# A change to a kernel

A Trainium2 kernel in Tile. Each change is traced through the code before it is run; then its result is given, and at the end why.

## The inputs

From the reference program:

~~~python
D_MODEL = 1024
BATCH = 1
SEQ = 512
DEPTH = 2
N_A_LAYERS = DEPTH // 2
N_B_LAYERS = DEPTH - N_A_LAYERS
N_HEADS = 16
HEAD_DIM = 64
N_KV_GROUPS = 4
HEADS_PER_GROUP = N_HEADS // N_KV_GROUPS
D_FF = 4 * D_MODEL
CONV_WIDTH = 3
CMP_BLOCK = 32
CMP_STRIDE = 16
SEL_BLOCK = 64
SEL_TOP_N = 16
WINDOW = 512
PHI_HIDDEN = 256
N_BUCKETS = 32
MAX_DISTANCE = 128
Q_BLOCK = 128
EPS = 1e-6
NEG_INF = -1e30
FORCED_SCORE = 1e9
kernel_name = "yoco_shortconv_nsa_hybrid"
_drawn_inputs = setup_inputs
def setup_inputs(seed: int = 0) -> dict:
    key = jax.random.key(seed)
    ks = jax.random.split(key, 22)
    f32 = jnp.float32
    D, H, G, dh = D_MODEL, N_HEADS, N_KV_GROUPS, HEAD_DIM
    def nrm(k, shape, scale):
        return jax.random.normal(k, shape, f32) * scale
    return {
        "x": nrm(ks[0], (BATCH, SEQ, D), 1.0),
        "rel_bias": nrm(ks[1], (N_BUCKETS, H), 0.5),
        "norm_mix": 1.0 + nrm(ks[2], (DEPTH, D), 0.1),
        "norm_mlp": 1.0 + nrm(ks[3], (DEPTH, D), 0.1),
        "mlp_w1": nrm(ks[4], (DEPTH, D, D_FF), D ** -0.5),
        "mlp_w2": nrm(ks[5], (DEPTH, D_FF, D), 0.5 * D_FF ** -0.5),
        "a_w_in": nrm(ks[6], (N_A_LAYERS, D, 3 * D), D ** -0.5),
        "a_conv_w": nrm(ks[7], (N_A_LAYERS, CONV_WIDTH, D), CONV_WIDTH ** -0.5),
        "a_w_out": nrm(ks[8], (N_A_LAYERS, D, D), D ** -0.5),
        "kv_norm": 1.0 + nrm(ks[9], (D,), 0.1),
        "w_kv": nrm(ks[10], (D, 6 * G * dh), D ** -0.5),
        "cmp_pe_k": nrm(ks[11], (CMP_BLOCK, dh), 0.1),
        "cmp_pe_v": nrm(ks[12], (CMP_BLOCK, dh), 0.1),
        "phi_k_w1": nrm(ks[13], (CMP_BLOCK * dh, PHI_HIDDEN), (CMP_BLOCK * dh) ** -0.5),
        "phi_k_w2": nrm(ks[14], (PHI_HIDDEN, dh), PHI_HIDDEN ** -0.5),
        "phi_v_w1": nrm(ks[15], (CMP_BLOCK * dh, PHI_HIDDEN), (CMP_BLOCK * dh) ** -0.5),
        "phi_v_w2": nrm(ks[16], (PHI_HIDDEN, dh), PHI_HIDDEN ** -0.5),
        "b_w_qg": nrm(ks[17], (N_B_LAYERS, D, H * dh + 3 * H), D ** -0.5),
        "b_w_o": nrm(ks[18], (N_B_LAYERS, H * dh, D), (H * dh) ** -0.5),
        "final_norm": 1.0 + nrm(ks[19], (D,), 0.1),
    }
def setup_inputs(seed=0):
    import zlib
    import numpy as np
    out = dict(_drawn_inputs(seed))
    spreads = {}
    factors = {'kv_norm': 3.348, 'cmp_pe_k': 8.0, 'cmp_pe_v': 3.63}
    for name, (base, spread) in spreads.items():
        noise = np.random.default_rng([zlib.crc32(name.encode()), seed]).standard_normal(out[name].shape)
        drawn = base * np.exp(spread * noise) if base else spread * noise
        out[name] = __import__('jax').numpy.asarray(drawn.astype(out[name].dtype))
    for name, factor in factors.items():
        out[name] = (out[name] * factor).astype(out[name].dtype)
    return out
~~~

## The kernel

This version passes the check below. Parts that the changes do not touch are left out, as marked.

~~~python
import math
from contextlib import ExitStack
import numpy as np
import concourse.bass as bass
import concourse.tile as tile
from concourse import mybir
from concourse._compat import with_exitstack
F32 = mybir.dt.float32
F16 = mybir.dt.float16
AF = mybir.ActivationFunctionType
OP = mybir.AluOpType
PSUM = bass.MemoryType.PSUM
DRAM = bass.MemoryType.DRAM
S, D, F, H, G, DH = 512, 1024, 4096, 16, 4, 64
EPS = 1e-6
SW = 256.0
# ... lines 17 to 19 left out
SR = 16.0
SQ = 64.0
SK = 4.0
SP = 1024.0
SV = 16.0
SO = 16.0
SL = SQ * SK
# ... lines 27 to 37 left out
def body(ctx, tc, x, rel_bias, norm_mix, norm_mlp, mlp_w1, mlp_w2, a_w_in, a_conv_w, a_w_out,
         kv_norm, w_kv, cmp_pe_k, cmp_pe_v, phi_k_w1, phi_k_w2, phi_v_w1, phi_v_w2,
         b_w_qg, b_w_o, final_norm, ident_c, onehot_c, out):
    nc = tc.nc
    PE, ACT, DVE, POOL = nc.tensor, nc.scalar, nc.vector, nc.gpsimd
# ... lines 43 to 46 left out
    psum = ctx.enter_context(pool("psum", space=PSUM))
    dram = ctx.enter_context(pool("dram", space=DRAM))
    turn = [0]
    def bank(tag, shape=(128, 512)):
        n = {"a": 2, "b": 2, "c": 2, "d": 1, "e": 1}[tag]
        return psum.tile(list(shape), F32, name=tag, bufs=n)
    def acc():
        turn[0] += 1
        return bank("aabbcc"[turn[0] % 6])
    pieces = []
    def cols(w, c0, n, scale, k0=0, kn=8):
        pieces.append((w[k0 * 128:(k0 + kn) * 128, c0:c0 + n].rearrange("(c p) n -> p c n", p=128),
                       (kn, n), scale))
    def up_pair(w, m):
        v = w.rearrange("(c p) (j m n) -> p c j m n", p=128, j=2, n=128)
        for k in (0, 4):
            pieces.append((v[:, k:k + 4, :, m, :], (4, 256), SW))
    def down_blocks(w, p, half):
        v = w.rearrange("(j c p) n -> c p j n", j=2, p=128)
        for c in range(8 * half, 8 * half + 8, 2):
            pieces.append(([v[c + k, :, :, p * 256:(p + 1) * 256] for k in range(2)], None, SW2))
# ... lines 68 to 73 left out
    def block(w, c0, scale=SW, k0=0, kn=8):
        for k in range(k0, k0 + kn, 4):
            cols(w, c0, 256, scale, k, 4)
    v = a_w_in[0].rearrange("(c p) (s n) -> c p s n", p=128, s=3)
    for c in range(8):
        pieces.append((v[c, :, :, 0:256], (3, 256), SW))
    for p in range(1, 4):
        for part in (1, 2, 0):
            block(a_w_in[0], part * D + p * 256)
# ... lines 83 to 100 stand in the diff
            cols(b_w_o[0], p * 256, 256, SW, 2 * g, 4)
    mlp_pieces(1)
    NS, NW, AHEAD, PIECE = 3, 4, 2, 1024
    NS2, NW2, AHEAD2, PIECE2 = 3, 4, 3, 2048
    W_SUMS = ((OP.add, 4, 0, 2), (OP.subtract, 5, 4, 1), (OP.subtract, 6, 1, 0), (OP.subtract, 7, 3, 5))
    R_SUMS = ((OP.subtract, 4, 0, 1), (OP.subtract, 5, 2, 4), (OP.subtract, 6, 2, 0), (OP.subtract, 7, 3, 5))
    PRODUCTS = ((1, 1), (3, 3), (5, 5), (6, 6), (4, 4), (7, 2), (2, 7))
    staged, ready = {}, {}
    pos = {"dma": 0, "cv": 0, "use": 0}
    def blocked(i):
        return pieces[i][1] is None
    def load_piece():
# ... lines 113 to 115 left out
        src, shape, _ = pieces[i]
        if shape is None:
            t = wk[0].tile([128, PIECE2], F32, name="wst2", bufs=NS2)
            for k, u in enumerate(src):
                nc.sync.dma_start(t[:, k * PIECE:k * PIECE + 512].rearrange("p (j n) -> p j n", j=2), u)
        else:
            t = wpool.tile([128, PIECE], F32, name="wst", bufs=NS)
            a, n = shape
            v = t[:, :a * n].rearrange("p (a n) -> p a n", a=a)
            if len(src.shape) == 4:
                v = v.rearrange("p a (j n) -> p a j n", j=2)
                for j in range(2):
                    nc.sync.dma_start(v[:, :, j], src[:, :, j])
            else:
                nc.sync.dma_start(v, src)
        staged[i] = t
        pos["dma"] += 1
    def convert_piece(step=1024):
# ... lines 134 to 136 left out
        _, shape, sc = pieces[i]
        t = staged.pop(i)
        pos["cv"] += 1
        if shape is None:
# ... lines 141 to 143 left out
            hi, lo = (wk[0].tile([128, 2, 7, 128], F16, name=n, bufs=NW2) for n in ("whi2", "wlo2"))
# ... lines 145 to 148 left out
        else:
            a, n = shape
            hi = wpool.tile([128, PIECE], F16, name="whi", bufs=NW)
            lo = wpool.tile([128, PIECE], F16, name="wlo", bufs=NW)
# ... lines 153 to 168 left out
        while i not in ready:
# ... lines 170 to 176 left out
        for _ in gen:
# ... lines 178 to 180 left out
    ones = const.tile([128, 1], F32, name="ones")
    DVE.memset(ones, 1.0)
    zero = const.tile([128, 1], F32, name="zero")
# ... lines 184 to 189 left out
        for _ in range(n):
# ... lines 191 to 194 left out
    ident = const.tile([128, 128], F32, name="ident")
# ... lines 196 to 205 left out
    def load_x(c0, c1):
        hs = slice(c0 * 128, c1 * 128)
# ... lines 208 to 222 left out
    X = const.tile([128, 8, S], F32, name="X")
    vec = const.tile([128, 64], F32, name="vec")
    pv = bank("e")
# ... lines 226 to 229 left out
    def new_split(p, name, bufs=1):
        return tuple(p.tile([128, 8, S], F16, name=name + e, bufs=bufs) for e in "hl")
# ... lines 232 to 239 left out
        ACT.activation(r, ss, AF.Sqrt, bias=eps, scale=1.0 / D)
# ... lines 241 to 244 left out
        DVE.tensor_tensor(t, r, r, op=OP.mult)
        DVE.tensor_tensor(t, t, a, op=OP.mult)
        DVE.scalar_tensor_tensor(r, t, 1.5, r, op0=OP.add, op1=OP.mult)
# ... lines 248 to 255 left out
        ACT.activation(t, p, AF.Copy, scale=scale)
        return t
    class SumSq:
        def __init__(self):
            self.acc = work.tile([128, S], F32, name="ssacc", bufs=1)
            self.n = 0
        def add(self, src):
            if self.n == 0:
                ACT.activation(self.acc, src, AF.Square)
            else:
                q = work.tile([128, S], F32, name="sq", bufs=1)
                ACT.activation(q, src, AF.Square)
                DVE.tensor_tensor(self.acc, self.acc, q, op=OP.add)
            self.n += 1
# ... lines 270 to 275 left out
        PE.matmul(ps, w[0], xs[0], start=start, stop=False)
        PE.matmul(ps, w[0], xs[1], start=False, stop=False)
        PE.matmul(ps, w[1], xs[0], start=False, stop=stop)
    def pair(xs, ps, kn=8, mid=None):
# ... lines 280 to 289 left out
    def ftile(name, bufs=2, n=S):
        return wk[0].tile([128, n], F32, name=name, bufs=bufs)
    def split_to(hi, lo, src, scale=1.0):
        ACT.activation(hi, src, AF.Copy, scale=scale)
        if scale == 1.0:
            DVE.tensor_tensor(lo, src, hi, op=OP.subtract)
        else:
            DVE.scalar_tensor_tensor(lo, src, scale, hi, op0=OP.mult, op1=OP.subtract)
    xs = new_split(wk[0], "x0")
    def x_chunk(c):
        p = bank("de"[c % 2])
        for t in range(4):
            last = PE.transpose(p[:, t * 128:(t + 1) * 128], xt[t][:, c * 128:(c + 1) * 128], ident)
# ... lines 303 to 315 left out
    for p in range(4):
        pc, pu, pb = [], [], []
        if p == 0:
            for dst in (pc, pu, pb):
                dst += [acc(), acc()]
            def first_pairs(dst, w, c):
                part = 1 if dst is pc else 2 if dst is pu else 0
# ... lines 323 to 355 left out
        for dst in (pc, pu, pb):
# ... lines 357 to 392 left out
    for p in range(4):
        po = [acc(), acc()]
# ... lines 395 to 404 left out
    def mlp_up(xs, ss, rh, half, rb):
        turn[0] = 1
        for p in range(8):
            ph = [acc(), acc()]
# ... lines 409 to 424 left out
    def combine(p, acc7, done):
        sc = 1.0 / (SR * SW2)
# ... lines 427 to 429 left out
        both = X[:, 2 * p:2 * p + 2, n2]
# ... lines 431 to 433 left out
        ACT.activation(p1, P1, AF.Copy, scale=sc)
# ... lines 435 to 444 left out
        E.tensor_tensor(both, both, wv, op=OP.add)
# ... lines 446 to 450 left out
    def mlp_down(rh, done, mid=None, last=None):
# ... lines 452 to 484 left out
    def first_half(hp, xs, ss):
        rh = tuple(hp.tile([128, 8, 7, 256], F16, name=n) for n in ("rh", "rl"))
# ... lines 487 to 491 left out
    with pool("hidden_a") as hp:
# ... lines 493 to 496 left out
        def done_a(p):
            for m in range(2):
                ss.add(X[:, 2 * p + m])
            for m in range(2):
                yield
                split_gain(xkv, 2 * p + m, X[:, 2 * p + m], "kv")
        mlp_down(rh, done_a)
    with pool("attn") as ap:
        wk[0] = ap
        xq = new_split(ap, "xq")
        for c in range(8):
            split_gain(xq, c, X[:, c], "mix1")
        KD = ap.tile([128, 2, 2, G, S], F16, name="KD")
        VT = ap.tile([128, 4, 2, 512], F16, name="VT")
        GT = ap.tile([128, 4, 48], F32, name="GT")
        KC = ap.tile([128, 2, G, 32], F16, name="KC")
        VC = ap.tile([128, 2, G, 4, 64], F16, name="VC")
        Qs = {}
        TG, TC = {}, {}
# ... lines 516 to 518 left out
        hmask = const.tile([128, 4], F32, name="hmask")
        DVE.memset(hmask, 0.0)
        for h in range(4):
            DVE.memset(hmask[32 * h:32 * h + 32, h:h + 1], SV / (SR * SW))
        ot = None
        def load_T(g):
            t = ap.tile([128, 4, TW], F32, name="T", bufs=2)
# ... lines 526 to 534 stand in the diff
            nonlocal rbk, rbq, rtok
            r = ss.r
            pr = broadcast_rows(r)
            rbk = row_tile(pr, SK / (SW * SX))
            rbq = row_tile(pr, SQ / 8.0 / (SW * SX))
            rtok = ap.tile([128, 2, 4], F32, name="rtok")
            DVE.tensor_scalar(rtok[:, 0], r, SV / (SW * SX), None, op0=OP.mult)
            DVE.tensor_scalar(rtok[:, 1], r, 1.0 / (SW * SX), None, op0=OP.mult)
        def scaled(ps, rb):
            t = ftile("at_s", 3)
# ... lines 545 to 550 stand in the diff
            po = [abank(), abank()]
            for half in range(2):
                w = next_piece()
                cv = ahead_fine()
                for c in range(4):
                    if mid and (half, c) == (1, 1):
                        mid()
                    for m in range(2):
                        k = 4 * half + c
# ... lines 560 to 566 stand in the diff
            while pos["cv"] < min(pos["use"] + AHEAD, len(pieces)):
                yield from convert_piece(512)
        def keys(br):
            po = yield from gated_pair(xkv, ss.rstd if rbk is None else None)
            if rbk is None:
                rows_after_first()
            for m in range(2):
                t = scaled(po[m], rbk)
                for s in range(2):
                    g, r = 2 * m + s, slice(64 * s, 64 * s + 64)
                    o = slice(64 - 64 * s, 128 - 64 * s)
                    ACT.activation(KD[r, br, 0, g], t[r], AF.Copy)
                    ACT.activation(KD[o, br, 0, g], t[r], AF.Copy)
                    DVE.tensor_tensor(KD[r, br, 1, g], t[r], KD[r, br, 0, g], op=OP.subtract)
                    DVE.tensor_tensor(KD[o, br, 1, g], t[r], KD[r, br, 0, g], op=OP.subtract)
                yield
        def values(br):
            ws = [next_piece(), next_piece()]
            cv = ahead_fine()
            b0, b1 = abank(), abank()
            ps = [b0[:, 0:256], b0[:, 256:512], b1[:, 0:256], b1[:, 256:512]]
            for t in range(4):
                for c in range(8):
                    lx = [u[:, c, t * 128:(t + 1) * 128] for u in xkv]
                    w = ws[c // 4]
                    PE.matmul(ps[t], lx[0], w[0][:, c % 4], start=c == 0, stop=False)
# ... lines 593 to 599 stand in the diff
                lo = VT[:, t, 1, br * 256:br * 256 + 256]
                ACT.activation(hi, ps[t], AF.Copy, scale=rtok[:, 0, t:t + 1])
                DVE.scalar_tensor_tensor(lo, ps[t], rtok[:, 0, t:t + 1], hi, op0=OP.mult, op1=OP.subtract)
            yield
        def gates():
            w = next_piece()
            pg = abank()
            for t in range(4):
                for c in range(8):
                    lx = [u[:, c, t * 128:(t + 1) * 128] for u in xq]
                    o = pg[:, t * 48:(t + 1) * 48]
                    PE.matmul(o, lx[0], w[0][:, c], start=c == 0, stop=False)
                    PE.matmul(o, lx[0], w[1][:, c], start=False, stop=False)
                    PE.matmul(o, lx[1], w[0][:, c], start=False, stop=c == 7)
                yield
            for t in range(4):
                ACT.activation(GT[:, t], pg[:, t * 48:(t + 1) * 48], AF.Sigmoid, bias=zero, scale=rtok[:, 1, t:t + 1])
            DVE.tensor_scalar(GT, GT, SO / (SP * SV), None, op0=OP.mult)
            gc = GT[:, 0].rearrange("p (h b) -> p h b", b=3)[:, :, 0]
            DVE.tensor_scalar(gc, gc, any_, None, op0=OP.mult)
# ... lines 620 to 626 stand in the diff
                    h, r = 2 * m + s, slice(64 * s, 64 * s + 64)
                    o = slice(64 - 64 * s, 128 - 64 * s)
                    ACT.activation(q[r, h], t[r], AF.Copy)
                    POOL.tensor_tensor(q[o, h], t[r], q[r, h], op=OP.subtract)
                yield
            Qs[g] = q
        def raw(which):
            po = yield from gated_pair(xkv)
            kr = ap.tile([128, 2, 8, S], F16, name="big", bufs=1)
            DVE.memset(kr[:, :, 4], 0.0)
            DVE.memset(kr[64:128, :, 0:4, S - 1:S], 0.0)
            for half in range(2):
                at = slice(half, S, 64)
                split_to(kr[:, 0, 4, at], kr[:, 1, 4, at], pet[:, which, 8 * half:8 * half + 8], SK)
            for m in range(2):
                t = ftile("at_s", 3)
# ... lines 643 to 649 stand in the diff
                    nc.sync.dma_start(kr[0:64, :, g, :], hl[r])
                    nc.sync.dma_start(kr[64:128, :, g, 0:S - 32], hl[r, :, 32:S])
                    nc.sync.dma_start(kr[64:128, :, g, S - 32:S - 1], hl[r, :, 1:32])
                yield
            KRs[which] = kr
        KRs = {}
        def phi(which):
            kr = KRs[which]
            ph = [bank("a"), bank("a")]
            for quarter in range(4):
                w = next_piece()
                cv = ahead_fine()
                for c in range(4):
                    cc = 4 * quarter + c
                    at = 64 * (cc % 8) + cc // 8
                    rhs = [kr[:, hl, 0:5, at:at + 31] for hl in range(2)]
                    for m in range(2):
# ... lines 667 to 688 stand in the diff
                        DVE.tensor_copy(w2[i][:, :, d], w[i])
                for m in range(2):
                    mm3(pk[:, 0:128], [u[:, m].rearrange("p a b -> p (a b)") for u in w2],
                        [hs[:, m, i].rearrange("p g j -> p (g j)") for i in range(2)], m == 0, m == 1)
# ... lines 693 to 700 stand in the diff
                for g in range(4):
                    o = pv[:, g * 64:(g + 1) * 64]
                    for m in range(2):
                        lh = [hd[:, m, i, g].rearrange("p h n -> p (h n)") for i in range(2)]
                        PE.matmul(o, lh[0], w[0][:, m], start=m == 0, stop=False)
# ... lines 706 to 712 stand in the diff
                yield
            drain(ahead())
        done = set()
        oT = {}
        ss2 = SumSq()
        xm = None
        def out_proj(g):
            for p in range(4):
                w = next_piece()
                cv = ahead_fine()
                po = [abank(), abank()]
                for c in range(4):
                    for m in range(2):
# ... lines 726 to 732 stand in the diff
                        ss2.add(X[:, 2 * p + m])
                if g == 2:
                    for m in range(2):
                        split_gain(xm, 2 * p + m, X[:, 2 * p + m], "mlp1")
                drain(cv)
# ... lines 738 to 945 stand in the diff
        lead_in[0] = True
        xm = new_split(work, "xs")
        drain(out_proj(2))
    xs = xm
    ss = ss2
    with pool("hidden_b") as hp:
# ... lines 952 to 955 left out
        fng = [work.tile([128, S], F32, name="rb", bufs=3) for _ in range(2)]
        for half in range(2):
            nc.gpsimd.dma_start(fng[half], bass.AP(tensor=final_norm.tensor, offset=final_norm.offset + half * S,
                                                   ap=[[0, 128], [1, S]]))
# ... lines 960 to 963 left out
        def square(v, t, k):
            junk = hp.tile([128, 2, S], F32, name="ml_t", bufs=1)[:, 0, 0:v.shape[1]]
            ACT.activation(junk, v, AF.Square, accum_out=ssf[:, t, k:k + 1])
        def turn_tokens(ps, t, tiles):
            for m, ch in enumerate(tiles):
                PE.transpose(ps[:, m * 128:(m + 1) * 128], X[:, ch, t * 128:(t + 1) * 128], ident)
        def token_major(p, h, tag):
            ps = bank(tag)
            for i in range(2):
                turn_tokens(ps[:, i * 256:(i + 1) * 256], 2 * h + i, (2 * p, 2 * p + 1))
            for i in range(2):
# ... lines 975 to 977 left out
                ACT.activation(o, v, AF.Copy)
                POOL.tensor_tensor(o, o, gains(p), op=OP.mult)
# ... lines 980 to 983 left out
        def done_b(p):
            yield
# ... lines 986 to 1001 left out
        def last_b(acc7, product):
            sc = 1.0 / (SR * SW2)
# ... lines 1004 to 1010 left out
            both = X[:, 6:8, n2]
# ... lines 1012 to 1051 left out
def kernel(**inputs):
# ... lines 1053 to 1059 left out
    for name in _INS + list(consts):
        a = np.ascontiguousarray(consts[name] if name in consts else inputs[name])
        key = name + "_dram"
        arrays[key] = a
        args.append(nc.dram_tensor(key, a.shape, _mybir.dt.from_np(a.dtype), kind="ExternalInput").ap())
    for i, (shape, dt) in enumerate(_OUTS):
        args.append(nc.dram_tensor(f"out_{i}_dram", shape, getattr(_mybir.dt, dt), kind="ExternalOutput").ap())
# ... lines 1067 to 1070 left out
~~~

## The check

Each version is built for the chip and then run in the instruction-level simulator with its race detector on. The run must end, and the outputs must be finite and agree with the reference within bounds. A version can fail by a data race, a semaphore race, a deadlock, NaN or inf, wrong values, a read of memory that it has not written, or a refusal by the build. The simulator fills memory that was never written with NaN and refuses most reads of bytes that still belong to an earlier tile. Tile gives a tile its slot at its first write; tiles of one tag take their slots in the order in which the code first writes them, while other ready work may be reordered; a deadlock over slots is found when the kernel is built.

## Change 1, to the kernel above

~~~diff
--- before.py
+++ after.py
@@ -83,18 +83,20 @@
     for p in range(4):
         block(a_w_out[0], p * 256)
     mlp_pieces(0)
-    for part in (2, 4, 3, 5):
-        block(w_kv, part * 256)
+    block(w_kv, 512)
+    block(b_w_qg[0], 0)
     cols(b_w_qg[0], 1024, 48, SW)
-    block(b_w_qg[0], 0)
+    block(w_kv, 768)
+    block(b_w_qg[0], 256)
+    block(w_kv, 1024)
+    block(w_kv, 1280)
+    block(b_w_qg[0], 512)
     block(w_kv, 0)
-    block(b_w_qg[0], 256)
     block(phi_k_w1, 0, SW, 0, 16)
     cols(phi_k_w2, 0, 64, SW, 0, 2)
     block(w_kv, 256)
     block(phi_v_w1, 0, SW, 0, 16)
     cols(phi_v_w2, 0, 64, SW, 0, 2)
-    block(b_w_qg[0], 512)
     block(b_w_qg[0], 768)
     for g in range(0, 4, 2):
         for p in range(4):
@@ -526,9 +528,9 @@
             nc.scalar.dma_start(t, bass.AP(tensor=ext_d.tensor, offset=ext_d.offset + 4 * g * EXT,
                                            ap=[[1, 128], [EXT, 4], [1, TW]]))
             TG[g] = t
-            c = ap.tile([128, 4, 32], F32, name="Tc", bufs=4)
-            DVE.tensor_copy(c, t[:, :, 0:512:16])
-            TC[g] = c
+            if g % 2 == 0:
+                TC[g // 2] = ap.tile([128, 2, 4, 32], F32, name="Tc", bufs=2)
+            DVE.tensor_copy(TC[g // 2][:, g % 2], t[:, :, 0:512:16])
         load_T(0)
         rbk = rbq = rtok = None
         def rows_after_first():
@@ -545,6 +547,10 @@
             DVE.tensor_tensor(t, ps, rb, op=OP.mult)
             return t
         lead_in = [True]
+        oturn = [0]
+        def obank():
+            oturn[0] += 1
+            return bank("de"[oturn[0] % 2])
         def abank():
             return acc() if lead_in[0] else bank("a")
         def gated_pair(xs, mid=None):
@@ -560,7 +566,7 @@
                         mm3(po[m], [u[:, c, m * 128:(m + 1) * 128] for u in w], [u[:, k] for u in xs],
                             k == 0, k == 7)
                         next(cv, None)
-                        yield
+                        yield 0.65
                 drain(cv)
             return po
         def ahead_fine():
@@ -593,7 +599,7 @@
                     PE.matmul(ps[t], lx[0], w[1][:, c % 4], start=False, stop=False)
                     PE.matmul(ps[t], lx[1], w[0][:, c % 4], start=False, stop=c == 7)
                     next(cv, None)
-                    yield
+                    yield 0.33
             drain(cv)
             for t in range(4):
                 hi = VT[:, t, 0, br * 256:br * 256 + 256]
@@ -620,7 +626,7 @@
             yield
         def queries(g):
             po = yield from gated_pair(xq)
-            q = ap.tile([128, 4, S], F16, name="Q", bufs=3)
+            q = ap.tile([128, 4, S], F16, name="Q", bufs=4)
             for m in range(2):
                 t = scaled(po[m], rbq)
                 for s in range(2):
@@ -643,7 +649,7 @@
                 by_stride = lambda a: a.rearrange("p (b r) -> p r b", r=16)
                 DVE.tensor_tensor(t.rearrange("p (r b) -> p r b", r=16), by_stride(po[m]), by_stride(rbk),
                                   op=OP.mult)
-                hl = ap.tile([128, 2, S], F16, name="kr_hl", bufs=1)
+                hl = ap.tile([128, 4, S], F16, name="kr_hl", bufs=1)[:, 0:2]
                 split_to(hl[:, 0], hl[:, 1], t)
                 for s in range(2):
                     g, r = 2 * m + s, slice(64 * s, 64 * s + 64)
@@ -667,22 +673,25 @@
                         o = ph[m][:, 0:155].rearrange("p (g j) -> p g j", g=5)
                         mm3(o, [u[:, c, m * 128:(m + 1) * 128] for u in w], rhs, cc == 0, cc == 15)
                         next(cv, None)
-                    yield
+                    yield 0.42
                 drain(cv)
             hs = ap.tile([128, 2, 2, G, 32], F16, name="phi_h", bufs=1)
             DVE.memset(hs[:, :, :, :, 31:32], 0.0)
             for m in range(2):
-                bcol = ap.tile([128, 1], F32, name="phi_b", bufs=2)
-                ACT.activation(bcol, ph[m][:, 124:125], AF.Copy, scale=1.0 / (SW * SK))
+                bias = ap.tile([128, 2], F32, name="phi_b", bufs=2)
+                ACT.activation(bias[:, 0:1], ph[m][:, 124:125], AF.Copy)
+                ACT.activation(bias[:, 1:2], ph[m][:, 124:125], AF.Copy, scale=0.5 / (SW * SK))
                 t = ap.tile([128, G, 31], F32, name="phi_t", bufs=2)
-                ACT.activation(t, ph[m][:, 0:124].rearrange("p (g j) -> p g j", g=4), AF.Silu,
-                               bias=bcol, scale=1.0 / (SW * SK))
-                split_to(hs[:, m, 0, :, 0:31], hs[:, m, 1, :, 0:31], t, SR)
+                v = ph[m][:, 0:124].rearrange("p (g j) -> p g j", g=4)
+                ACT.activation(t, v, AF.Tanh, bias=bias[:, 1:2], scale=0.5 / (SW * SK))
+                ACT.activation(t, t, AF.Identity, bias=ones)
+                DVE.scalar_tensor_tensor(t, v, bias[:, 0:1], t, op0=OP.add, op1=OP.mult)
+                split_to(hs[:, m, 0, :, 0:31], hs[:, m, 1, :, 0:31], t, 0.5 * SR / (SW * SK))
             for _ in range(4):
                 yield
             w = next_piece()
             if which == 0:
-                pk = bank("e")
+                pk = bank("c")
                 w2 = [ap.tile([128, 2, 2, 64], F16, name=f"phi_w2{i}") for i in range(2)]
                 for i in range(2):
                     for d in range(2):
@@ -693,8 +702,9 @@
                 split_to(KC[:, 0], KC[:, 1], pk[:, 0:128].rearrange("p (g j) -> p g j", g=4), SK / (SR * SW))
                 yield
             else:
-                pv = bank("e")
-                hd = ap.tile([128, 2, 2, G, 4, 32], F16, name="phi_hd")
+                pv = bank("c")
+                hd = ap.tile([128, 4, S], F16, name="kr_hl", bufs=1).rearrange(
+                    "p (m i) (g h n) -> p m i g h n", m=2, g=G, h=4)
                 for m in range(2):
                     for i in range(2):
                         DVE.tensor_copy(hd[:, m, i], hs[:, m, i][:, :, None, :].to_broadcast([128, G, 4, 32]))
@@ -706,7 +716,7 @@
                         PE.matmul(o, lh[0], w[1][:, m], start=False, stop=False)
                         PE.matmul(o, lh[1], w[0][:, m], start=False, stop=m == 1)
                 for g in range(4):
-                    t = ap.tile([128, 4, 64], F32, name="vc_t", bufs=1)
+                    t = ftile("at_s", 3)[:, 0:256].rearrange("p (h d) -> p h d", h=4)
                     DVE.tensor_tensor(t, pv[:, None, g * 64:(g + 1) * 64].to_broadcast([128, 4, 64]),
                                       hmask[:, :, None].to_broadcast([128, 4, 64]), op=OP.mult)
                     split_to(VC[:, 0, g], VC[:, 1, g], t)
@@ -726,7 +736,7 @@
                         mm3(po[m], [u[:, c, m * 128:(m + 1) * 128] for u in w], [u[:, 2 * g + c] for u in ot],
                             c == 0, c == 3)
                         next(cv, None)
-                        yield
+                        yield 0.65
                 for m in range(2):
                     residual_in(po[m], 2 * p + m, 1.0 / (SO * SW))
                     if g == 2:
@@ -738,208 +748,249 @@
         def marked(name, gen):
             yield from gen
             done.add(name)
-        for k in (marked("ks", keys(0)), marked("kw", keys(1)), values(0), values(1), gates(),
-                  marked("q0", queries(0))):
+        for k in (keys(0), marked("q0", queries(0)), gates()):
             drain(k)
         lead_in[0] = False
-        og = {}
-        parts = {}
-        def add_part(g, qb, t):
-            k = (g, qb)
-            if g not in og:
-                og[g] = ap.tile([128, 4, 256], F32, name="o", bufs=2)
-            if k not in parts:
-                parts[k] = 1
-                return og[g][:, qb], False
-            return og[g][:, qb], True
-        def finish(g, qb):
+        og, parts, keep = {}, {}, {}
+        def add_parts(g, n, qb, src, scale):
+            if (g // 2, qb) not in og:
+                og[g // 2, qb] = ap.tile([128, 2, 256], F32, name="o", bufs=6)
+            dst = og[g // 2, qb][:, g % 2:g % 2 + n].rearrange("p g (h d) -> p (g h) d", d=64)
+            nb, nh = src.shape[1], src.shape[2]
+            was = [parts.get((g + i, qb), 0) for i in range(n)]
+            assert n == 1 or len({w > 0 for w in was}) == 1
+            for i in range(n):
+                parts[g + i, qb] = was[i] + 1
+            flat = lambda u: u.rearrange("p b h d -> p (b h) d")
+            sc = scale[:, :, None].to_broadcast([128, nb * nh, 64])
+            if not was[0] and nb == 1:
+                DVE.tensor_tensor(dst, flat(src), sc, op=OP.mult)
+                return
+            t = ap.tile([128, 512], F32, name="o_t", bufs=1)[:, 0:nb * nh * 64].rearrange(
+                "p (b h d) -> p b h d", b=nb, d=64)
+            DVE.tensor_tensor(flat(t), flat(src), sc, op=OP.mult)
+            if not was[0]:
+                POOL.tensor_tensor(dst, t[:, 0], t[:, 1], op=OP.add)
+            else:
+                for b in range(nb):
+                    POOL.tensor_tensor(dst, dst, t[:, b], op=OP.add)
+        def all_parts(g):
+            return 3 if g < 2 else 2
+        def finish(g, n, qb):
             nonlocal ot
             if ot is None:
                 o16 = ap.tile([128, 2, 8, S], F16, name="big", bufs=1)
                 ot = (o16[:, 0], o16[:, 1])
             p = bank("c")
-            for i in range(2):
-                PE.transpose(p[:, i * 128:(i + 1) * 128], og[g][:, qb, i * 128:(i + 1) * 128], ident)
-            d = [u[:, 2 * g:2 * g + 2, qb * 128:(qb + 1) * 128] for u in ot]
-            split_to(d[0], d[1], p[:, 0:256].rearrange("p (i q) -> p i q", i=2))
-            if qb == 3:
-                done.add(f"o{g}")
-        class Item:
-            def need(self):
-                return []
-        obank = {}
-        class Full(Item):
-            def __init__(self, g, qb, br, h):
-                self.g, self.qb, self.br, self.h = g, qb, br, h
+            for j in range(n):
+                for i in range(2):
+                    PE.transpose(p[:, (2 * j + i) * 128:(2 * j + i + 1) * 128],
+                                 og[g // 2, qb][:, (g + j) % 2, i * 128:(i + 1) * 128], ident)
+            d = [u[:, 2 * g:2 * (g + n), qb * 128:(qb + 1) * 128] for u in ot]
+            split_to(d[0], d[1], p[:, 0:n * 256].rearrange("p (i q) -> p i q", i=2 * n))
+            for j in range(n):
+                finished[g + j] += 1
+            if finished[0] == finished[1] == 4:
+                done.add("o1")
+        finished = [0] * 4
+        class Full:
+            def __init__(self, g, qb, br, heads):
+                self.g, self.qb, self.br, self.heads = g, qb, br, heads
                 self.nb = qb + 1
                 self.nk = 128 * self.nb
+                self.w = self.nk * len(heads)
             def need(self):
-                return [f"q{self.g}"]
+                return [f"q{self.g}"] + (["k1"] if self.br else [])
+            def need3(self):
+                return [f"v{self.br}"]
+            def key(self):
+                return (self.g, self.qb, self.br if self.g < 2 else None)
             def st0(self):
-                g, qb, br, h, nk = self.g, self.qb, self.br, self.h, self.nk
-                if (g, qb) not in obank:
-                    obank[g, qb] = [None, ap.tile([128, 8], F32, name="l", bufs=3)]
-                l = obank[g, qb][1]
+                g, qb, br, nk = self.g, self.qb, self.br, self.nk
+                if self.key() not in keep:
+                    keep[self.key()] = [None, ap.tile([128, 8], F32, name="l", bufs=6)]
+                l = keep[self.key()][1]
                 s = bank("b")
-                q = Qs[g][:, h, qb * 128:(qb + 1) * 128]
-                PE.matmul(s[:, :nk], q, KD[:, br, 0, g, :nk], start=True, stop=False)
-                PE.matmul(s[:, :nk], q, KD[:, br, 1, g, :nk], start=False, stop=True)
+                for j, h in enumerate(self.heads):
+                    q = Qs[g][:, h, qb * 128:(qb + 1) * 128]
+                    o = s[:, j * nk:(j + 1) * nk]
+                    PE.matmul(o, q, KD[:, br, 0, g, :nk], start=True, stop=False)
+                    PE.matmul(o, q, KD[:, br, 1, g, :nk], start=False, stop=True)
                 lg = ftile("at_s", 3)
-                mn = ap.tile([128, 1], F32, name="at_m", bufs=3)
+                mn = ap.tile([128, 4], F32, name="at_m", bufs=3)
+                self.p = ftile("at_p", 3)
                 lo = 128 * qb + PAD
-                DVE.tensor_tensor_reduce(lg[:, :nk], s[:, :nk], TG[g][:, h, lo:lo - nk:-1], -1.0 / SL, 3e38,
-                                         OP.add, OP.min, mn)
-                self.p = ftile("at_p", 3)
-                ACT.activation(self.p[:, :nk], lg[:, :nk], AF.Exp, bias=mn, scale=-1.0,
-                               accum_out=l[:, br * 4 + h:br * 4 + h + 1])
+                for j, h in enumerate(self.heads):
+                    w = slice(j * nk, (j + 1) * nk)
+                    DVE.tensor_tensor_reduce(lg[:, w], s[:, w], TG[g][:, h, lo:lo - nk:-1], -1.0 / SL, 3e38,
+                                             OP.add, OP.min, mn[:, j:j + 1])
+                    ACT.activation(self.p[:, w], lg[:, w], AF.Exp, bias=mn[:, j:j + 1], scale=-1.0,
+                                   accum_out=l[:, br * 4 + h:br * 4 + h + 1])
             def st1(self):
                 pt = bank("c")
-                for b in range(self.nb):
+                for b in range(self.w // 128):
                     PE.transpose(pt[:, b * 128:(b + 1) * 128], self.p[:, b * 128:(b + 1) * 128], ident)
-                self.pt = [ap.tile([128, S], F16, name=n, bufs=3) for n in ("at_ph", "at_pl")]
-                self.ps = pt[:, :self.nk]
-                ACT.activation(self.pt[0][:, :self.nk], self.ps, AF.Copy, scale=SP)
-            def st2(self):
-                DVE.scalar_tensor_tensor(self.pt[1][:, :self.nk], self.ps, SP, self.pt[0][:, :self.nk],
-                                         op0=OP.mult, op1=OP.subtract)
-            def st3(self):
-                g, qb, br, h = self.g, self.qb, self.br, self.h
-                ob = obank[g, qb]
-                if ob[0] is None:
-                    ob[0] = bank("d")
-                o = ob[0][:, (br * 4 + h) * 64:(br * 4 + h) * 64 + 64]
-                vc = slice(br * 256 + g * 64, br * 256 + g * 64 + 64)
-                for b in range(self.nb):
-                    ph, pl = (u[:, b * 128:(b + 1) * 128] for u in self.pt)
-                    PE.matmul(o, ph, VT[:, b, 0, vc], start=b == 0, stop=False)
-                    PE.matmul(o, ph, VT[:, b, 1, vc], start=False, stop=False)
-                    PE.matmul(o, pl, VT[:, b, 0, vc], start=False, stop=b == self.nb - 1)
-                self.last = br == 1 and h == 3
-                if self.last:
-                    rl = ap.tile([128, 8], F32, name="rl", bufs=2)
-                    DVE.reciprocal(rl, ob[1])
-                    gt = GT[:, qb, 12 * g:12 * g + 12].rearrange("p (h b) -> p b h", b=3)[:, 1:3]
-                    DVE.tensor_tensor(rl.rearrange("p (b h) -> p b h", b=2), rl.rearrange("p (b h) -> p b h", b=2),
-                                      gt, op=OP.mult)
-                    t = ap.tile([128, 2, 256], F32, name="o_t", bufs=1)
-                    DVE.tensor_tensor(t.rearrange("p b (h d) -> p (b h) d", d=64),
-                                      ob[0].rearrange("p (e d) -> p e d", d=64),
-                                      rl[:, :, None].to_broadcast([128, 8, 64]), op=OP.mult)
-                    dst, second = add_part(g, qb, None)
-                    if second:
-                        POOL.tensor_tensor(dst, dst, t[:, 0], op=OP.add)
-                        POOL.tensor_tensor(dst, dst, t[:, 1], op=OP.add)
-                    else:
-                        POOL.tensor_tensor(dst, t[:, 0], t[:, 1], op=OP.add)
-                    self.second = second
-            def st4(self):
-                if self.last and self.second:
-                    finish(self.g, self.qb)
-        class Cmp(Item):
-            def __init__(self, g, qb):
-                self.g, self.qb = g, qb
-                self.n = 8 * qb + 8
-            def need(self):
-                return [f"q{self.g}", "cmp"]
-            def st0(self):
-                g, qb, n = self.g, self.qb, self.n
-                s = bank("b")[:, 0:128].rearrange("p (h n) -> p h n", h=4)
-                for h in range(4):
-                    q = Qs[g][:, h, qb * 128:(qb + 1) * 128]
-                    PE.matmul(s[:, h, :n], q, KC[:, 0, g, :n], start=True, stop=False)
-                    PE.matmul(s[:, h, :n], q, KC[:, 1, g, :n], start=False, stop=True)
-                lg = ap.tile([128, 4, 32], F32, name="c_s", bufs=2)
-                i = 8 * qb + 7
-                tv = TC[g][:, :, i::-1] if i - n < 0 else TC[g][:, :, i:i - n:-1]
-                DVE.tensor_tensor(lg[:, :, :n], s[:, :, :n], tv, op=OP.add)
-                mx = ap.tile([128, 4], F32, name="c_m", bufs=2)
-                DVE.tensor_reduce(mx, lg[:, :, :n], axis=mybir.AxisListType.X, op=OP.max)
-                DVE.tensor_tensor(lg[:, :, :n], lg[:, :, :n], mx[:, :, None].to_broadcast([128, 4, n]),
-                                  op=OP.subtract)
-                self.p = ap.tile([128, 4, 32], F32, name="c_p", bufs=3)
-                if n < 32:
-                    POOL.memset(self.p[:, :, n:], 0.0)
-                ACT.activation(self.p[:, :, :n], lg[:, :, :n], AF.Exp, bias=zero, scale=1.0 / SL)
-                self.l = ap.tile([128, 4], F32, name="c_l", bufs=5)
-                DVE.tensor_reduce(self.l, self.p[:, :, :n], axis=mybir.AxisListType.X, op=OP.add)
-            def st1(self):
-                pt = bank("c")
-                PE.transpose(pt[:, 0:128], self.p.rearrange("p h n -> p (h n)"), ident)
-                self.pt = [ap.tile([128, 128], F16, name=n, bufs=3) for n in ("c_ph", "c_pl")]
-                self.ps = pt[:, 0:128]
+                self.pt = [ap.tile([128, S], F16, name=n, bufs=3)[:, :self.w] for n in ("at_ph", "at_pl")]
+                self.ps = pt[:, :self.w]
                 ACT.activation(self.pt[0], self.ps, AF.Copy, scale=SP)
             def st2(self):
                 DVE.scalar_tensor_tensor(self.pt[1], self.ps, SP, self.pt[0], op0=OP.mult, op1=OP.subtract)
             def st3(self):
-                g, qb = self.g, self.qb
-                po = bank("e")[:, 0:256]
-                vc = [VC[:, i, g].rearrange("p h d -> p (h d)") for i in range(2)]
-                PE.matmul(po, self.pt[0], vc[0], start=True, stop=False)
-                PE.matmul(po, self.pt[0], vc[1], start=False, stop=False)
-                PE.matmul(po, self.pt[1], vc[0], start=False, stop=True)
-                rl = ap.tile([128, 4], F32, name="rlc", bufs=2)
+                g, qb, br = self.g, self.qb, self.br
+                k = keep[self.key()]
+                if k[0] is None:
+                    k[0] = obank()
+                vc = slice(br * 256 + g * 64, br * 256 + g * 64 + 64)
+                for j, h in enumerate(self.heads):
+                    o = k[0][:, (br * 4 + h) * 64:(br * 4 + h) * 64 + 64]
+                    for b in range(self.nb):
+                        at = j * self.nk + b * 128
+                        ph, pl = (u[:, at:at + 128] for u in self.pt)
+                        PE.matmul(o, ph, VT[:, b, 0, vc], start=b == 0, stop=False)
+                        PE.matmul(o, ph, VT[:, b, 1, vc], start=False, stop=False)
+                        PE.matmul(o, pl, VT[:, b, 0, vc], start=False, stop=b == self.nb - 1)
+                if self.heads[-1] == 3 and (br == 1 or g < 2):
+                    b0, nb = (br, 1) if g < 2 else (0, 2)
+                    by = lambda u: u.rearrange("p (b h) -> p b h", h=4)
+                    rl = ap.tile([128, 8], F32, name="rl", bufs=2)[:, 0:4 * nb]
+                    gt = GT[:, qb, 12 * g:12 * g + 12].rearrange("p (h b) -> p b h", b=3)[:, 1 + b0:1 + b0 + nb]
+                    DVE.reciprocal(rl, k[1][:, 4 * b0:4 * (b0 + nb)])
+                    DVE.tensor_tensor(by(rl), by(rl), gt, op=OP.mult)
+                    add_parts(g, 1, qb, k[0][:, 256 * b0:256 * (b0 + nb)].rearrange(
+                        "p (b h d) -> p b h d", b=nb, d=64), rl)
+                    self.last = parts[g, qb] == all_parts(g)
+                else:
+                    self.last = False
+            def st4(self):
+                if self.last:
+                    finish(self.g, 1, self.qb)
+        class Cmp:
+            def __init__(self, gp, qb):
+                self.gp, self.qb = gp, qb
+                self.n = 8 * qb + 8
+            def need(self):
+                return [f"q{2 * self.gp}", f"q{2 * self.gp + 1}", "cmp"]
+            def need3(self):
+                return []
+            def st0(self):
+                gp, qb, n = self.gp, self.qb, self.n
+                s = bank("b")[:, 0:256].rearrange("p (h n) -> p h n", h=8)
+                for j in range(8):
+                    g, h = 2 * gp + j // 4, j % 4
+                    q = Qs[g][:, h, qb * 128:(qb + 1) * 128]
+                    PE.matmul(s[:, j, :n], q, KC[:, 0, g, :n], start=True, stop=False)
+                    PE.matmul(s[:, j, :n], q, KC[:, 1, g, :n], start=False, stop=True)
+                lg = ftile("at_s", 3)[:, 0:256].rearrange("p (h n) -> p h n", h=8)
+                i = 8 * qb + 7
+                tc_ = TC[gp].rearrange("p g h n -> p (g h) n")
+                tv = tc_[:, :, i::-1] if i - n < 0 else tc_[:, :, i:i - n:-1]
+                DVE.tensor_tensor(lg[:, :, :n], s[:, :, :n], tv, op=OP.add)
+                mx = ap.tile([128, 8], F32, name="c_m", bufs=2)
+                DVE.tensor_reduce(mx, lg[:, :, :n], axis=mybir.AxisListType.X, op=OP.max)
+                DVE.tensor_tensor(lg[:, :, :n], lg[:, :, :n], mx[:, :, None].to_broadcast([128, 8, n]),
+                                  op=OP.subtract)
+                self.p = ftile("at_p", 3)[:, 0:256].rearrange("p (h n) -> p h n", h=8)
+                if n < 32:
+                    POOL.memset(self.p[:, :, n:], 0.0)
+                ACT.activation(self.p[:, :, :n], lg[:, :, :n], AF.Exp, bias=zero, scale=1.0 / SL)
+                self.l = ap.tile([128, 8], F32, name="c_l", bufs=4)
+                DVE.tensor_reduce(self.l, self.p[:, :, :n], axis=mybir.AxisListType.X, op=OP.add)
+            def st1(self):
+                pt = bank("c")
+                for j in range(2):
+                    PE.transpose(pt[:, j * 128:(j + 1) * 128],
+                                 self.p[:, 4 * j:4 * j + 4].rearrange("p h n -> p (h n)"), ident)
+                self.pt = [ap.tile([128, S], F16, name=n, bufs=3)[:, 0:256] for n in ("at_ph", "at_pl")]
+                self.ps = pt[:, 0:256]
+                ACT.activation(self.pt[0], self.ps, AF.Copy, scale=SP)
+            def st2(self):
+                DVE.scalar_tensor_tensor(self.pt[1], self.ps, SP, self.pt[0], op0=OP.mult, op1=OP.subtract)
+            def st3(self):
+                gp, qb = self.gp, self.qb
+                po = bank("c")
+                for j in range(2):
+                    ph, pl = (u[:, j * 128:(j + 1) * 128] for u in self.pt)
+                    vc = [VC[:, i, 2 * gp + j].rearrange("p h d -> p (h d)") for i in range(2)]
+                    o = po[:, j * 256:(j + 1) * 256]
+                    PE.matmul(o, ph, vc[0], start=True, stop=False)
+                    PE.matmul(o, ph, vc[1], start=False, stop=False)
+                    PE.matmul(o, pl, vc[0], start=False, stop=True)
+                rl = ap.tile([128, 8], F32, name="rlc", bufs=2)
+                gt = GT[:, qb, 24 * gp:24 * gp + 24].rearrange("p (h b) -> p h b", b=3)[:, :, 0]
                 DVE.reciprocal(rl, self.l)
-                gt = GT[:, qb, 12 * g:12 * g + 12].rearrange("p (h b) -> p h b", b=3)[:, :, 0]
                 DVE.tensor_tensor(rl, rl, gt, op=OP.mult)
-                dst, second = add_part(g, qb, None)
-                d3 = dst.rearrange("p (h d) -> p h d", d=64)
-                p3 = po.rearrange("p (h d) -> p h d", d=64)
-                r3 = rl[:, :, None].to_broadcast([128, 4, 64])
-                if second:
-                    t = ap.tile([128, 256], F32, name="oc_t", bufs=2)
-                    DVE.tensor_tensor(t.rearrange("p (h d) -> p h d", d=64), p3, r3, op=OP.mult)
-                    POOL.tensor_tensor(dst, dst, t, op=OP.add)
+                src = po.rearrange("p (b h d) -> p b h d", b=1, d=64)
+                gs = [2 * gp, 2 * gp + 1]
+                if len({parts.get((g, qb), 0) > 0 for g in gs}) == 1:
+                    add_parts(2 * gp, 2, qb, src, rl)
                 else:
-                    DVE.tensor_tensor(d3, p3, r3, op=OP.mult)
-                self.second = second
+                    for j, g in enumerate(gs):
+                        add_parts(g, 1, qb, src[:, :, 4 * j:4 * j + 4], rl[:, 4 * j:4 * j + 4])
+                self.last = [g for g in gs if parts[g, qb] == all_parts(g)]
             def st4(self):
-                if self.second:
-                    finish(self.g, self.qb)
-        def full(g):
-            return [Full(g, qb, br, h) for qb in range(4) for br in range(2) for h in range(4)]
-        def cmps(g):
-            return [Cmp(g, qb) for qb in range(4)]
-        items = full(0) + full(1) + cmps(0) + cmps(1) + full(2) + cmps(2) + cmps(3) + full(3)
+                if self.last:
+                    finish(self.last[0], len(self.last), self.qb)
+        def heads_of(qb):
+            n = max(1, 4 >> qb) if qb < 2 else 1
+            return [tuple(range(h, h + n)) for h in range(0, 4, n)]
+        def branch(g, br):
+            return [Full(g, qb, br, hs) for qb in range(4) for hs in heads_of(qb)]
+        def both(g, order):
+            return [Full(g, qb, br, hs) for qb in order for br in range(2) for hs in heads_of(qb)]
+        def mixed(items, extra, start, step):
+            r = []
+            for i, it in enumerate(items):
+                k, m = divmod(i - start, step)
+                if i >= start and m == 0 and k < len(extra):
+                    r.append(extra[k])
+                r.append(it)
+            assert len(r) == len(items) + len(extra)
+            return r
+        A = branch(0, 0) + branch(1, 0) + branch(0, 1) + branch(1, 1)
+        B = mixed(both(2, (0, 1, 2, 3)), [Cmp(0, qb) for qb in range(4)], 10, 3)
+        C = mixed(both(3, (3, 2, 1, 0)), [Cmp(1, qb) for qb in (3, 2, 1, 0)], 4, 4)
+        items = A + B + C
+        at_item = {len(A) - 7: lambda: load_T(2), len(A) + 1: lambda: load_T(3)}
+        load_T(1)
         def background():
+            yield from marked("v0", values(0))
+            yield from marked("q1", queries(1))
+            yield from marked("k1", keys(1))
+            yield from marked("v1", values(1))
+            yield from marked("q2", queries(2))
             yield from raw(0)
-            yield from marked("q1", queries(1))
             yield from phi(0)
             yield from raw(1)
             yield from marked("cmp", phi(1))
-            yield from marked("q2", queries(2))
             yield from marked("q3", queries(3))
             while "o1" not in done:
                 yield "wait"
             yield from out_proj(0)
         bg = background()
-        def run_bg(n):
-            for _ in range(n):
-                if next(bg, "end") in ("wait", "end"):
-                    return
+        def ensure(names):
+            for k in names:
+                while k not in done:
+                    if next(bg, "end") in ("wait", "end"):
+                        raise RuntimeError(k)
         lead = {1: 2, 2: 3, 3: 4, 4: 6}
         credit = 0.0
         for i in range(len(items) + 6):
             if i < len(items):
-                it = items[i]
-                for k in it.need():
-                    while k not in done:
-                        if next(bg, "end") == "end":
-                            raise RuntimeError(k)
-                if isinstance(it, Full):
-                    if it.g not in TG:
-                        load_T(it.g)
-                    if (it.qb, it.br, it.h) == (2, 0, 0) and it.g < 3 and it.g + 1 not in TG:
-                        load_T(it.g + 1)
-                elif it.g not in TC:
-                    load_T(it.g)
-                it.st0()
-            credit += 1.7 if i < 64 else 0.9
-            while credit >= 1.0:
-                run_bg(1)
-                credit -= 1.0
+                ensure(items[i].need())
+                at_item.get(i, lambda: None)()
+                items[i].st0()
+            credit += 1.25 if "q3" not in done else 0.9
+            while credit > 0.0:
+                u = next(bg, "end")
+                if u in ("wait", "end"):
+                    credit = 0.0
+                else:
+                    credit -= u or 0.1
             for s in (1, 2, 3, 4):
                 j = i - lead[s]
                 if 0 <= j < len(items):
+                    if s == 3:
+                        ensure(items[j].need3())
                     getattr(items[j], f"st{s}")()
         for _ in bg:
             pass
~~~

### Trace

1. Hunks in order.
- Piece list: `block(w_kv, ...)` and `block(b_w_qg[0], ...)` are reordered.
- `load_T`: tag `Tc` becomes [128,2,4,32], bufs 2.
- `obank()` alternates PSUM tags d and e, one slot each.
- Yields gain weights 0.65, 0.33, 0.42.
- `Q` bufs 3 to 4; `kr_hl` becomes [128,4,S], sliced `[:, 0:2]`.
- `phi`: Silu becomes Tanh, Identity and a product; `pk`, `pv` move from e to c; `hd` uses tag `kr_hl`; `vc_t` becomes `at_s`.
- Attention: Full takes several heads, Cmp takes a group pair; new `add_parts`, `finish`, item order, background order and credit.

2. Do pieces still meet their users? The foreground drains keys(0), queries(0), gates; the list gives w_kv 512, b_w_qg 0, cols 1024. The background takes values(0), q1, keys(1), values(1), q2, raw(0), phi(0), raw(1), phi(1), q3. The list gives 768, 256, 1024, 1280, 512, w_kv 0, phi_k, w_kv 256, phi_v, 768. These match, and out_proj follows. `rbk`, `rbq`, `rtok` are set in keys(0), before q0 and gates read them.

3. Does values overrun the ring of converted pieces? It holds two, `AHEAD` is 2, and `NW` is 4. That depth is unchanged.

4. Tanh form. With c = 1/(SW*SK), z = (v+b)c. The first ACT gives tanh(0.5cv + 0.5cb) = tanh(z/2). Identity with `bias=ones` adds 1. The product is (v+b)(1+tanh), and `0.5 * SR / (SW * SK)` turns it into SR*z*sigmoid(z), as before. `v` is the only PSUM tensor in the scalar_tensor_tensor; in-place `t` has identical patterns. `ones` is memset at the start. Tanh shares a table set with exp, according to the Trainium skill's page on activation LUTs. Values agree.

5. `hd` in `kr_hl`: 4 rows of 512 split to m=2, i=2 and g=4, h=4, n=32; 4*4*32 = 512. The DVE copies, one per (m,i), write everything before the matmuls read. The earlier `kr_hl` tiles of raw(1) end with their DMAs, already emitted.

6. SBUF size per partition. Growth: Q +4096, kr_hl +2048, o 12288-8192 = +4096. Removed: phi_hd 4096, vc_t 1024, c_s 1024, c_p 1536, c_ph/c_pl 1536, oc_t 2048, together 11264. Net is -1024 plus under a hundred bytes for l, mn, c_m, c_l, rlc. Tc stays 2048. The pool does not grow.

7. Item lists. `heads_of`: qb0 gives one tuple of 4, qb1 two tuples of 2, qb2 and qb3 four singles; widths are 512, 512, 384, 512, each within a 2 KiB bank. branch has 1+2+4+4 = 11 items, A has 44, each `both` 22. B inserts before 10, 13, 16, 19; C before 4, 8, 12, 16; both asserts in `mixed` hold.

8. Tag T, two slots. load_T(2) runs at item 37; TG[0] is last read at item 32. load_T(3) runs at 45; TG[1] is last read at 43. TG[2] is first read at 44, TG[3] in C. The slots free in time. TC[0] is filled by load_T(0) and load_T(1) before any Cmp; TC[1] is complete at 45.

9. Item tags. At loop i, st0(i) writes `at_p` while i-1 and i-2 await st1: three live, bufs 3. `at_ph` is written in st1(i-2) and read in st3(i-4): three live, bufs 3. `l` lives from st0 to the last head's st3; small keys at qb0 and qb1 put at most four or five in that window, against bufs 6. For g<2 only columns 4*br..4*br+3 are written, and `4 * b0:4 * (b0 + nb)` reads just those.

10. Tag `o`, six slots, suspected deadlock. A creates (0,0) to (0,3). B needs (1,0), (1,1), filling six. (1,2) is first written by st3 of item 13 of `both`, position 15, loop 44+15+4 = 63. Cmp(0,0) at position 10 reaches st4 at loop 60 and transposes (0,0), its last reader. (1,3) at position 25 writes at loop 73; Cmp(0,1) finished at 64. No cycle.

11. Parts. For g<2: br 0, br 1 and Cmp make 3, then `finish(0, 2, qb)`. For g=2: Full 1, Cmp 2. For g=3 Cmp comes first: Cmp(1,3) sees was 1 and 0, so each group is added separately; g=2 finishes there, and g=3 finishes on Full's second part. Cmp(1,2), (1,1), (1,0) stand before items 8, 12, 16, before g=3's part at that qb, so they take the same path. `finished[0] == finished[1] == 4` sets o1 within B's tail.

12. The split path passes `src[:, :, 4 * j:4 * j + 4]`, shape [128,1,4,64] with b stride 512 and h stride 64, through "p b h d -> p (b h) d". Does the merge demand stride 4*64 = 256? b has size 1, so no address depends on its stride, and the merged pattern is well defined. Whether the rearranger insists is not in the printed lines; the Trainium skill does not say. Elsewhere the merged strides agree (512 = 8*64, 256 = 4*64).

13. PSUM c, two slots. pt(i-3) is live until st2 at loop i; bg may take c for `pk` before st1(i-2) takes another. The reader st2(i-3) depends on its own ACT copy and on an `at_pl` slot freed by st3(i-6), not on the waiting transpose, so it can proceed while the transpose waits. Cmp's `po` is read inside st3, and `finish` reads its bank at once. No wait returns to itself. Tags d and e: each key's bank is written in st3 and read by add_parts at its last head, before the bank's second next key.

14. Accumulation groups in shared banks. Heads in `s` and in `k[0]`, the two halves of `po`, and the g slices of `pv` each run start to stop before the next starts. The Trainium skill's PSUM page says a start clears bits, not data, so finished slices keep their values.

15. Tag `big`, one slot. `ot` is created at the first finish, which needs a Cmp, which needs "cmp", so phi(1) has emitted its last read of kr. raw(1)'s kr follows phi(0). Q has four slots for four groups, so q3 waits for nothing.

16. `ensure` raises on "wait", but that yield comes only after q3, and every needed name is set by then. v0 and v1 are ensured before st3, k1 before st0. Float yields compare safely with strings, and None costs 0.1, so the credit loop ends.

17. Cmp operands: i-n = -1 always, so `i::-1` yields n elements. p is filled by the POOL memset beyond n and Exp below, then transposed in full. GT columns 24*gp..+23 give eight heads. POOL touches only SBUF: in `add_parts`, `dst` and `t`.

18. Weighing: nothing certain was found. The doubtful point is the size-1 merge in step 12, a possible build refusal. The riskiest new access is the reuse of the six `o` slots, closed by Cmp(0,0)'s st4 at loop 60 ahead of loop 63. The forecast is a pass.

Verdict before the run: it passes the check (chance of passing: 84 in 100).

### Result

The version passed the check. It also gave the right result on a Trainium2 chip.

## Why change 1 passed

A near version deadlocked:

~~~text
DeadlockException: Deadlock detected!
Tile e_7944 (needed by I-7945, InstMatmult from kernel.py::914) is waiting for a slot of tag 'e' (without tag= or offset=, a tile's tag is its name) of pool 'psum' (bufs=1); all of that tag's slots are held by e_7634.
Tile whi_8761 (needed by I-8763, InstActivation from kernel.py::158) is waiting for a slot of tag 'whi' (without tag= or offset=, a tile's tag is its name) of pool 'weights' (bufs=4); all of that tag's slots are held by whi_7585, whi_7719, whi_8299, whi_8503.
[cut]
~~~

From that version to this one:

~~~diff
--- before.py
+++ after.py
@@ -855,5 +855,6 @@
                     rl = ap.tile([128, 8], F32, name="rl", bufs=2)[:, 0:4 * nb]
                     gt = GT[:, qb, 12 * g:12 * g + 12].rearrange("p (h b) -> p b h", b=3)[:, 1 + b0:1 + b0 + nb]
-                    DVE.tensor_tensor(by(rl), gt, by(k[1][:, 4 * b0:4 * (b0 + nb)]), op=OP.divide)
+                    DVE.reciprocal(rl, k[1][:, 4 * b0:4 * (b0 + nb)])
+                    DVE.tensor_tensor(by(rl), by(rl), gt, op=OP.mult)
                     add_parts(g, 1, qb, k[0][:, 256 * b0:256 * (b0 + nb)].rearrange(
                         "p (b h d) -> p b h d", b=nb, d=64), rl)
@@ -907,5 +908,5 @@
             def st3(self):
                 gp, qb = self.gp, self.qb
-                po = obank()
+                po = bank("c")
                 for j in range(2):
                     ph, pl = (u[:, j * 128:(j + 1) * 128] for u in self.pt)
@@ -917,5 +918,6 @@
                 rl = ap.tile([128, 8], F32, name="rlc", bufs=2)
                 gt = GT[:, qb, 24 * gp:24 * gp + 24].rearrange("p (h b) -> p h b", b=3)[:, :, 0]
-                DVE.tensor_tensor(rl, gt, self.l, op=OP.divide)
+                DVE.reciprocal(rl, self.l)
+                DVE.tensor_tensor(rl, rl, gt, op=OP.mult)
                 src = po.rearrange("p (b h d) -> p b h d", b=1, d=64)
                 gs = [2 * gp, 2 * gp + 1]
~~~

The weak point is the two one-slot tags behind `obank()`. A Full key takes its bank at its first `st3` and keeps it until `add_parts` at its last head. Here only Full keys call `obank()`, and `Cmp.st3` has `po = bank("c")`, so each key alternates with the one before it and two live keys never share a tag.

The near version had `po = obank()` in `Cmp.st3`. Count the calls:
- A makes 16, one per (g, qb, br).
- In B, g=2 makes call 17 for qb 0, 18 for qb 1 and 19 for qb 2. 19 is odd, so it takes e.
- Cmp(0,0), before item 10, is call 20 and takes d.
- Cmp(0,1), before item 13, is call 21 and wants e.

Item 13 is the last head of qb 2, so e is still held. That agrees with the message: a matmul needs `e_7944`, and `e_7634` holds the slot. By the line numbers of the diff's hunks, line 914 of the near version is the first matmul of `Cmp.st3`, so the tile that waits is its `po`. The message does not say which Cmp waits or which key holds the slot; those come from the count. The `whi` line is likely a consequence of the stalled matmuls.

The replaced `OP.divide` lines allocate no PSUM bank, and the message does not mention them. Their effect alone is not run. The rule comes from the code and the message: a one-slot tag must be released before its next first write can go, so that release must not itself wait, directly or through other tiles, on that write.

The trace in hindsight. Step 13 decided it: Cmp's `po` is in c and is read within `st3`, and d and e serve only Full keys. It did not work out what a Cmp on d or e would do inside a key, and step 18 ranked the `o` slots as riskier.

Step 11 is loose in "sets o1 within B's tail". Cmp(0,3) is item 66 (44+22), and its `st4` runs at loop 72. B's last item is 69, so by then C's items have begun their `st0`, though B's last `st4` runs only at loop 75; it is harmless.

The pass settles the size-1 merge doubted in step 12. The other recounts hold: net -1024 bytes, and loops 60, 63, 64 and 73. Step 13's claim "No wait returns to itself" was asserted more than traced.

To carry over. When a short-lived tile joins a rotation of one-slot PSUM tags whose other users hold a bank over several items, count the turns through the interleaved item list. Check that the short tile never lands on the tag of a holder whose last item comes later and cannot run ahead of it.
